# Transformer block: state-space branch, stick-breaking attention, output gates, feed-forward network

A Trainium2 kernel in Tile, and a series of changes to it. Each change is traced through the code, then its result is given.

The kernel keeps fp32 accuracy on the Tensor engine by splitting the operands of its large products into a rounded part `hi` and a residual `lo` and summing three products in `mm3`. Most weights are loaded by DMA into `raw` tiles of pool `wp` (eight slots), split into `whi` and `wlo` tiles (four slots each), and multiplied into eight PSUM banks created once. Most intermediate tiles live in 53 numbered single-slot tags, which `get` and `put` hand out while the code is traced; `bk` hands out PSUM banks in the same way. The feed-forward part multiplies pairs of column blocks by a scheme with seven products, in a loop over `dp` with 10 trips. The framework derives the semaphore waits that the data needs from the recorded reads and writes, and `prio` chooses which ready instruction is preferred.

## The inputs

The reference program's inputs, by name, type and shape:

~~~text
x: float32 [1, 512, 1024]
c: float32 [1, 1024]
w_ada: float32 [1, 1024, 6144]
b_ada: float32 [1, 6144]
w_in: float32 [1, 1024, 4096]
w_sb_up: float32 [1, 512, 1024]
ssm_a_re: float32 [1, 32, 64]
ssm_a_im: float32 [1, 32, 64]
ssm_log_dt: float32 [1, 32]
ssm_b_re: float32 [1, 32, 64, 16]
ssm_b_im: float32 [1, 32, 64, 16]
ssm_c_re: float32 [1, 32, 16, 64]
ssm_c_im: float32 [1, 32, 16, 64]
ssm_d: float32 [1, 512]
w_glu: float32 [1, 512, 512]
b_glu: float32 [1, 512]
w_ssm_up: float32 [1, 512, 1024]
w_out: float32 [1, 1024, 1024]
ln1_g: float32 [1, 1024]
ln1_b: float32 [1, 1024]
w_ffn_in: float32 [1, 1024, 5632]
w_ffn_out: float32 [1, 2816, 1024]
ln2_g: float32 [1, 1024]
ln2_b: float32 [1, 1024]
~~~

## The kernel

This version passes the check below. Parts that the changes do not touch are left out, as marked.

~~~python
import math
from collections import deque
from contextlib import ExitStack, contextmanager
import numpy as np
import concourse.bacc as bacc
import concourse.bass as bass
import concourse.tile as tile
from concourse import mybir
from concourse.bass_utils import run_bass_kernel_spmd
from concourse.masks import make_identity
F32 = mybir.dt.float32
F32R = mybir.dt.float32r
I32 = mybir.dt.int32
AF = mybir.ActivationFunctionType
ALU = mybir.AluOpType
P = 128
S = 512
D = 1024
KC = D // P
NT = S // P
T = 4
NQ = 16
FH = 2816
NF = FH // P
ALPHA = 2.0 ** 0.25
EPS = 1e-5
BIG = 1e30
MAGIC = 1.5 * 2.0 ** 23
def _parts(x, bits):
    out = []
    for b in bits:
        m = 2.0 ** (b - 1 - math.floor(math.log2(abs(x))))
        out.append(math.floor(x * m) / m)
        x -= out[-1]
    return out + [float(np.float32(x))]
C1, C2, C3 = _parts(2 * math.pi, (8, 10))
C23 = float(np.float32(2 * math.pi - C1))
LN2A, LN2B = _parts(math.log(2.0), (14,))
NS = 53
NRAW = 8
NHI = 4
LATER = {**{("gate", i): 1 for i in range(9, 16)}, **{("up", i): 1 for i in range(4)}, ("out", 0): 1}
GPRE = 8
KEEP = 4
CUT = 3
PL = 5
TAIL = 256
ENG, FENG = "VGVVVGVGGGGVVGGG", "GGGV"
XE, BE, ME, HE = "VVVV", "VVVV", "VVAVAAAV", "VVVVVVVV"
LAST = 6
FIRST = 2
ND = (NF - FIRST) // 2
class Slots:
    def __init__(self, things):
        self.free = deque(things)
    def get(self):
        return self.free.popleft()
    def put(self, *things):
        self.free.extend(things)
def _build(tc, I, out):
    nc = tc.nc
    V, G = nc.vector, nc.gpsimd
    tt, ts, stt = V.tensor_tensor, V.tensor_scalar, V.scalar_tensor_tensor
    act, acopy = nc.scalar.activation, nc.scalar.copy
    cnt = [0]
    def nm(s):
        cnt[0] += 1
        return f"{s}_{cnt[0]}"
    names = ["first", "feed", "ssm", "qkv", "later", "attn", "gates", "mix", "ffn"]
    streams = {n: 100000 * (i + 1) for i, n in enumerate(names)}
    @contextmanager
    def prio(name):
        old = tc.cur_priority
        tc.cur_priority = streams[name]
        yield
        streams[name] = tc.cur_priority
        tc.cur_priority = old
    sig, lns = [], []
    @contextmanager
    def after(instrs):
        with ExitStack() as st:
            for i in instrs:
                st.enter_context(tc.issue_after(i.ins))
            yield
    def exp_table(instrs):
        with after(instrs):
            return nc.scalar.preload_act_table_set("natural_log_exp_and_others")
    const = tc.alloc_tile_pool(name="const", bufs=1)
    wp = tc.alloc_tile_pool(name="wp", bufs=2)
    psp = tc.alloc_tile_pool(name="psp", bufs=1, space=bass.MemoryType.PSUM)
    def ct(shape, s, dt=F32):
        return const.tile(shape, dt, tag=s, name=s)
    hbuf = [ct([P, KC, S], f"h{i}", F32R) for i in range(2)]
    hpairs = [[h[:, k, :] for h in hbuf] for k in range(KC)]
    places = deque(range(NS))
    tiles = {}
    def get(dt=F32):
        i = places.popleft()
        ap = const.tile([P, 512], dt, tag=f"s{i}", name=nm(f"s{i}"))
        tiles[id(ap)] = (i, ap)
        return ap
    def put(*aps):
        for ap in aps:
            places.append(tiles.pop(id(ap))[0])
    banks = [psp.tile([P, 512], F32, tag=f"b{i}", name=f"b{i}") for i in range(8)]
    def load(o, i):
        return tc.keep_in_program_order(nc.sync.dma_start(out=o, in_=i))
    def mm(o, lhsT, rhs, start, stop, **kw):
        return nc.tensor.matmul(o, lhsT, rhs, start=start, stop=stop, skip_group_check=True, **kw)
    def mm3(o, a, b, start, stop):
        r = mm(o, a[0], b[0], start, False)
        mm(o, a[0], b[1], False, False)
        mm(o, a[1], b[0], False, stop)
        return r
    def sub(dst, a, b, eng=V):
        return eng.tensor_tensor(dst, a, b, ALU.subtract)
    def split(x, n=512, eng=V, keep=False):
        h, l = get(F32R), get(F32R)
        acopy(h[:, :n], x[:, :n])
        sub(l[:, :n], x[:, :n], h[:, :n], eng)
        if not keep:
            put(x)
        return h, l
    def unit(view, a, b, eng=V):
        with prio("feed"):
            raw = wp.tile([P, D], F32, tag="raw", name=nm("raw"), bufs=NRAW)
            load(raw.rearrange("p (a b) -> p a b", a=a), view)
            hi = wp.tile([P, D], F32R, tag="whi", name=nm("whi"), bufs=NHI)
            lo = wp.tile([P, D], F32R, tag="wlo", name=nm("wlo"), bufs=NHI)
            acopy(hi, raw)
            if eng is None:
                act(lo, raw, AF.Copy, scale=-1.0)
                G.dma_start(out=lo, in_=raw, accum_op=ALU.add)
            else:
                sub(lo, raw, hi, eng)
        return hi.rearrange("p (a b) -> p a b", a=a), lo.rearrange("p (a b) -> p a b", a=a)
    def slot_unit(view, a, b, eng=V):
        raw = wp.tile([P, D], F32, tag="raw", name=nm("raw"), bufs=NRAW)
        load(raw.rearrange("p (a b) -> p a b", a=a), view)
        return [split(raw[:, h * 512:(h + 1) * 512], 512, eng, keep=True) for h in range(2)]
    def bc(ap, shape, axes):
        for a in axes:
            ap = ap.unsqueeze(a)
        return ap.to_broadcast(shape)
    rows128 = lambda ap: ap.rearrange("(k p) n -> p k n", p=P)
    w_in, w_glu, w_up, w_sb = rows128(I["w_in"]), rows128(I["w_glu"]), rows128(I["w_ssm_up"]), rows128(I["w_sb_up"])
    w_o, w_f, w_d, w_ada = rows128(I["w_out"]), rows128(I["w_ffn_in"]), rows128(I["w_ffn_out"]), rows128(I["w_ada"])
    cv = ct([P, KC], "cv")
    bfm = ct([P, 48], "bfm")
    xs = [[get(), get()] for _ in range(NT)]
    spar_, sbc_ = get(), [get(), get()]
    spar = spar_[:, 0:64]
    with prio("first"):
        for i in range(NT):
            for j in range(2):
                load(xs[i][j], I["x"][i * P:(i + 1) * P, j * 512:(j + 1) * 512])
            if i == 1:
                load(cv, I["c_t"])
# ... lines 159 to 175 left out
    act(ca, cv, AF.Exp, scale=-1.0)
    V.tensor_scalar_add(ca, ca, 1.0)
    V.reciprocal(ca, ca)
    V.tensor_mul(ca, ca, cv)
    V.tensor_copy(caz[:, :, 0:1], ca.unsqueeze(2))
    for j in (1, 4):
        V.tensor_scalar_add(bfm[:, j * 8:j * 8 + 8], bfm[:, j * 8:j * 8 + 8], 1.0)
    bview = bfm.rearrange("p (j k) -> p j k", j=6)
    def ada_acc(dst, src, n, init=None):
        m = D // n
        for k in range(KC):
            if k % m == 0:
                raw = wp.tile([P, D], F32, tag="raw", name=nm("ra"), bufs=NRAW).rearrange("p (k n) -> p k n", k=m)
                load(raw, src[:, k:k + m, :])
            r_ = raw[:, k % m, :]
            if k == 0 and init is None:
                ts(dst, r_, ca[:, 0:1], None, ALU.mult)
            else:
                stt(dst, r_, ca[:, k:k + 1], init if k == 0 else dst, ALU.mult, ALU.add)
    def ada_gate(j, i, dst):
        col = j * D + i * 256
        G.memset(dst, 0.0)
        load(dst[0:1, :], I["b_ada"][0:1, col:col + 256])
        ada_acc(dst, w_ada[:, :, col:col + 256], 256, dst)
    def ada_gate_pe(j, i, dst):
        col = j * D + i * 256
        G.memset(dst, 0.0)
        load(dst[0:1, :], I["b_ada"][0:1, col:col + 256])
        o = bk.get()
        for k0 in (0, 4):
            raw = wp.tile([P, D], F32, tag="raw", name=nm("ra"), bufs=NRAW).rearrange("p (k n) -> p k n", k=4)
            load(raw, w_ada[:, k0:k0 + 4, col:col + 256])
            for g in range(4):
                mm(o[32 * g:32 * g + 32, 0:256], caz[:, k0 + g, :], raw[:, g, :], k0 == 0, k0 == 4, tile_position=(0, 32 * g))
        tt(dst, o[:, 0:256], dst, ALU.add)
        bk.put(o)
    def bcast(name):
        g = []
        for i in range(2):
            x_ = get()
            load(x_, I[name][0:1, i * 512:(i + 1) * 512].partition_broadcast(P))
            g.append(x_)
        return g
    def norm_stats(halves, pre=()):
        st = wp.tile([P, 4, 6], F32, tag="st", name=nm("st"), bufs=4)
        mv = wp.tile([P, 4], F32, tag="mv", name=nm("mv"), bufs=8)
        for i, x in enumerate(halves):
            V.bn_stats(st[:, i, :], x)
        V.bn_aggr(mv[:, 0:2], st[:, 0:len(halves)].rearrange("p a b -> p (a b)"))
        with after(pre):
            act(mv[:, 2:3], mv[:, 1:2], AF.Ln, bias=eps_c)
            lns.append(act(mv[:, 2:3], mv[:, 2:3], AF.Exp, scale=-0.5))
        stt(mv[:, 3:4], mv[:, 0:1], -1.0, mv[:, 2:3], ALU.mult, ALU.mult)
        return mv[:, 0:1], mv[:, 2:3], mv[:, 3:4]
    def cols(slot, widths):
        o, r = 0, []
        for w in widths:
            r.append(slot[:, o:o + w])
            o += w
        assert o <= 512
        return r
    with prio("first"):
        stats = [norm_stats(x) for x in xs]
        for j in range(2):
            for i in range(NT):
                mu, rstd, nmr = stats[i]
                if j:
                    act(xs[i][j], xs[i][j], AF.Identity, bias=nmr, scale=rstd)
                else:
                    ts(xs[i][j], xs[i][j], mu, rstd, ALU.subtract, ALU.mult)
        pu, pq = banks[0:4], banks[4:6]
        hT = hpairs
    mods = {}
    ws_ = {}
    def prep(kc):
        with prio("first"):
            if kc < 2 or kc % 2 == 0:
                n = 1 if kc < 2 else 2
                raws = {}
                kk = KC // n
                for m in range(2):
                    for k in range(0, KC, kk):
                        raw = wp.tile([P, D], F32, tag=("whi", "wlo")[m], name=nm("wa"), bufs=NHI)
                        raws[k, m] = raw.rearrange("p (k n) -> p k n", n=n * P)
                for k in range(0, KC, step := kk // 2 if n == 1 else kk):
                    for m in range(2):
                        k1 = k - k % kk
                        load(raws[k1, m][:, k - k1:k - k1 + step], w_ada[:, k:k + step, m * D + kc * P:m * D + (kc + n) * P])
                pa = banks[6]
                nk = KC * n // 2
                for k in range(nk):
                    for g in range(4):
                        k_ = k if n == 2 else (g % 2) * nk + k
                        r = k_ % kk
                        mm(pa[32 * g:32 * g + 32, 0:P], caz[:, k_, :], raws[k_ - r, g // 2][:, r, g % n * P:g % n * P + P],
                           k == 0, k == nk - 1, tile_position=(0, 32 * g))
                ac = get()
# ... lines 273 to 282 left out
            wr, wq = get(), get()
            load(wr, w_in[:, kc, 1536:2048])
            load(wq[:, 0:256], w_in[:, kc, 0:256])
            if kc == PL:
                for i in range(2):
                    load(sbc_[i].rearrange("p (a b) -> p a b", a=2),
                         I["ssm_bc"][:, 2 * i:2 * i + 2].rearrange("p a q c -> p a (q c)"))
            wu_ = split(wr, eng=G)
            wq_ = split(wq, 256)
            tp = banks[7]
# ... lines 293 to 305 left out
    def ramp(kc):
        if kc + 1 < KC:
            prep(kc + 1)
        with prio("first"):
            (wu_, wq_), h = ws_.pop(kc), hT[kc]
            f, l = kc == 0, kc == KC - 1
            for m in range(T):
                tok = [a.rearrange("p (j l) -> p l j", l=T)[:, m, :] for a in h]
                mm3(pu[m], tok, wu_, f, l)
            for m in range(2):
                mm3(pq[m], [a[:, m * P:(m + 1) * P] for a in wq_], h, f, l)
            put(*wu_, *wq_)
# ... lines 318 to 320 left out
    def rounded(e, n, x, by, less=0.0):
        e.tensor_scalar(n, x, by, less, ALU.mult, ALU.subtract)
        e.tensor_scalar(n, n, MAGIC, MAGIC, ALU.add, ALU.subtract)
    def reduce_angle(e, p_, n, parts, less=0.125):
        rounded(e, n, p_, 1.0 / (2 * math.pi), less)
        for c in parts:
            e.scalar_tensor_tensor(p_, n, -c, p_, ALU.mult, ALU.add)
# ... lines 328 to 341 left out
    def sincos(sn, cs, a):
        for o, b in ((sn, nhpi_c), (cs, zero_c)):
            act(o, a, AF.Abs, bias=b)
            sins.append(act(o, o, AF.Sin, scale=-1.0, bias=hpi_c))
# ... lines 346 to 426 left out
    def fbank():
        fcnt[0] += 1
        return banks[6 + fcnt[0] % 2]
    def fm_one(view, h, K=KC, o=None, eng=V):
        w = unit(view, K, P, eng) if K == KC else view
        o = fbank() if o is None else o
        for kc in range(K):
            mm3(o, [x[:, kc, :] for x in w], h[kc], kc == 0, kc == K - 1)
        return o
    qT, kT, vT = ([get() for _ in range(4)] for _ in range(3))
    gm_acc, sf_acc = [], []
    gpre = [get() for _ in range(GPRE)]
    gs, gb = [], []
    def evac_q(p_, i, dst, scale):
        with prio("feed"):
            act(dst[i], p_, AF.Copy, scale=scale)
    U = [get() for _ in range(4)]
    with prio("first"):
        for l in range(T):
            for s in range(4):
# ... lines 447 to 452 left out
    sA, sB = slice(0, 64), slice(64, 128)
    def cmul_part(dst, x, y, z, w, op, nl, eng=V):
        a_, b_ = get(), get()
        a, b = (x_[:, :64 * nl].rearrange("p (q l c) -> p q l c", q=4, l=nl) for x_ in (a_, b_))
        eng.tensor_tensor(a, x, y, ALU.mult)
        eng.tensor_tensor(b, z, w, ALU.mult)
        eng.tensor_tensor(dst[sA][..., 0, :], a[sA], b[sA], op)
        eng.tensor_tensor(dst[sB][..., 1, :], a[sB], b[sB], op)
        put(a_, b_)
    def ssm_slice(s):
# ... lines 463 to 473 left out
        LT = []
# ... lines 475 to 479 left out
            acopy(LT[i], pt)
            bk.put(pt)
        pt = bk.get()
        for q in range(4):
            nc.tensor.transpose(pt[:, q * P:(q + 1) * P], U[s][:, q * P:(q + 1) * P], ident)
        UT = get()
        acopy(UT, pt)
        bk.put(pt)
        put(U[s])
        shc = [P, 4, 5, 16]
        ce = []
        for i in range(2):
            x_ = wp.tile([P, D], F32, tag="raw", name=nm("ce"), bufs=NRAW)[:, 0:640]
            G.memset(x_, 0.0)
            ce.append(x_.rearrange("p (q l g c) -> p q l g c", q=4, l=5, g=2))
        l5 = [bc(x[:, q4, 0:5], shc, [3]) for x in (lre, lim, nre, nim)]
        cr_, ci_ = bc(c_re[:, q4], shc, [2]), bc(c_im[:, q4], shc, [2])
        cmul_part(ce[0], l5[0], cr_, l5[1], ci_, ALU.subtract, 5, G)
        cmul_part(ce[1], l5[3], cr_, l5[2], ci_, ALU.add, 5, G)
        pd = bk.get()
        bb = [get(), get()]
        for i in range(2):
            acopy(bb[i].rearrange("p (q l c) -> p q l c", q=4, l=T),
                  bc(bl[i][:, :, T - 1].rearrange("p q g c -> p q (g c)"), [P, 4, T, 32], [2]))
        put(*bl_)
        for q in range(4):
            for i in range(2):
                mm(pd[:, q * P:(q + 1) * P], bb[i][:, q * P:(q + 1) * P],
                   ce[i][:, q, 0:T].rearrange("p l g c -> p (l g c)"), i == 0 and q == 0, i == 1)
        put(*bb)
        Dm = get()
# ... lines 511 to 548 left out
        py = bk.get()
        for q in range(4):
            qs = slice(q * P, (q + 1) * P)
            mm(py[:, qs], xr[:, qs], ce[0][:, q, 1:5].rearrange("p l g c -> p (l g c)"), q == 0, False)
            mm(py[:, qs], xi[:, qs], ce[1][:, q, 1:5].rearrange("p l g c -> p (l g c)"), False, False)
            mm(py[:, qs], UT[:, qs], Dm[:, qs], False, True)
        put(xr, xi, UT, Dm)
        y_ = get()
        acopy(y_.rearrange("p (l q c) -> p l q c", l=T, q=4), py.rearrange("p (q l c) -> p l q c", q=4, l=T))
        bk.put(py)
        return y_
    def qk_tile(i):
        o = fm_one(w_in[:, :, 256 + P * i:256 + P + P * i], hT, eng=None)
        if i < 2:
            evac_q(o, 2 + i, qT, 0.125)
        else:
            evac_q(o, i - 2, kT, 1.0)
    def v_tiles(i):
        us = [unit(w_in[:, k:k + 4, 1024 + 256 * i:1280 + 256 * i], 4, 256, None) for k in (0, 4)]
        for m2 in range(2):
            o = fbank()
            for m in range(2):
                tk = slice((2 * m2 + m) * P, (2 * m2 + m + 1) * P)
                for kc in range(KC):
                    mm3(o[:, m * 256:(m + 1) * 256], [a[:, tk] for a in hT[kc]],
                        [x[:, kc % 4, :] for x in us[kc // 4]], kc == 0 and m == 0, kc == KC - 1)
            with prio("feed"):
                for h in range(2):
                    acopy(vT[2 * i + h].rearrange("p (k c) -> p k c", k=NT)[:, 2 * m2:2 * m2 + 2, :],
                          o.rearrange("p (m c) -> p m c", m=2)[:, :, h * P:(h + 1) * P])
    def gate_w(i):
        col = (3072, 2048)[i // 8] + P * (i % 8)
        return w_in[:, :, col:col + P]
    glu_w = [w_glu[:, :, 128 * m:128 * m + 256] for m in (0, 2)]
    up_w = [[w[:, :, 256 * i:256 * i + 256] for w in (w_up, w_sb)] for i in range(4)]
    def gate_tile(i, eng):
        lst = (gs, gb)[i // 8]
        o = fm_one(gate_w(i), hT, eng=eng)
        with prio("feed"):
            g = gpre.pop(0) if gpre else get()
            acopy(g, o)
        lst.append(g)
    with prio("ssm"):
        ys = []
    dense = [lambda i=i: qk_tile(i) for i in range(6)] + [lambda i=i: v_tiles(i) for i in range(2)]
    for s in range(4):
        with prio("ssm"):
            ys.append(ssm_slice(s))
        with prio("qkv"):
            for f in dense[2 * s:2 * s + 2]:
                f()
    put(spar_, *sbc_, *spp)
    HALVES = [(0, [(384, [(0, 0, 256), (1, 256, 128)])]),
              (256, [(512, [(0, 0, 256), (1, 256, 256)]), (384, [(2, 0, 256), (3, 256, 128)])])]
    HEAD = slice(0, 64), slice(64, 128)
    attnT = []
    last_exp = []
    def half_head(a, q_, k_, kl, vs, at, q0, layout, Z):
        rows = HEAD[a]
        q2_, k2_ = q_[a], k_[a]
        first = lambda kb: max(q0, kb * P)
        loc = {kb: (i, o, w) for i, (n, bl) in enumerate(layout) for kb, o, w in bl}
        kbs = sorted(loc)
        for kb in kbs:
            i, o, w = loc[kb]
            ks, qs = slice(kb * P, kb * P + P), slice(first(kb), q0 + 256)
            oz = Z[i][:, o:o + w]
            mm(oz, k2_[:, ks], q2_[:, qs], o == 0, False)
            mm(oz, kl[a][:, ks], q2_[:, qs], False, False)
        twice = lambda x: x.unsqueeze(1).to_broadcast([P, 2, x.shape[-1]])
        blocks = [z.rearrange("p (b c) -> p b c", c=256) for z in Z]
        mm(blocks[-1][:, :, 0:P], bigI, twice(negtri), False, False)
        L = []
        for i, (n, bl) in enumerate(layout):
            e = get()
            ef = e[:, :n]
            ts(ef, Z[i][:, :n], 40.0, None, ALU.min)
            act(ef, ef, AF.Exp)
            act(ef, ef, AF.Ln, bias=one_c)
            tt(ef, Z[i][:, :n], ef, ALU.max)
            L.append(split(e, n))
        for i, (n, bl) in enumerate(layout):
            for l in L[i]:
                mm(Z[i][:, :n], negtri, l[:, :n], False, False)
        for p_ in range(2):
            last = L[-1][p_]
            if len(Z) > 1:
                mm(Z[0][:, 0:256], negones, L[0][p_][:, 256:512], False, False)
                mm(blocks[0], negones, twice(last[:, 0:256]), False, False)
                mm(blocks[0][:, :, P:256], negones, twice(last[:, 256:384]), False, p_ == 1)
            mm(Z[-1][:, P:256], negones, last[:, 256:384], False, p_ == 1)
        for l in L:
            put(*l)
        W = []
# ... lines 643 to 647 left out
        for kb in kbs:
            i, o, w = loc[kb]
            vt = vs[a][:, kb * P:(kb + 1) * P]
            for p_ in range(2):
                mm(pa[:, first(kb) - q0:], vt, W[i][p_][:, o:o + w], kb == 0 and p_ == 0, kb == kbs[-1] and p_ == 1)
        for w in W:
            put(*w)
# ... lines 655 to 658 left out
    def later(at):
        with prio("later"):
            for _ in range(LATER.get(at, 0)):
                i = len(pieces)
                pieces.append(at)
                if i % 2 == 0:
                    (gm_acc if i < 4 else sf_acc).append(get())
                if i < 4:
                    ada_gate(2, i, gm_acc[i // 2][:, i % 2 * 256:i % 2 * 256 + 256])
                    continue
                j = i - 4
                ada_acc(sf_acc[j // 2][:, j % 2 * 256:j % 2 * 256 + 256], w_ada[:, :, 3 * D + j * 256:3 * D + j * 256 + 256], 256)
    with prio("attn"):
        exp_table(sins)
    for hp in range(4):
        with prio("attn"):
            at = get()
            q_, k_, kl = ([get(F32R), get(F32R)] for _ in range(3))
            for a in range(2):
                r, r2 = HEAD[a], HEAD[1 - a]
                acopy(q_[a][r, :], qT[hp][r, :])
                sub(q_[a][r2, :], qT[hp][r, :], q_[a][r, :])
                acopy(k_[a][r, :], kT[hp][r, :])
                acopy(k_[a][r2, :], kT[hp][r, :])
# ... lines 683 to 718 left out
    def sigmoid(o, i, **kw):
        with after(gelus + crit):
            sig.append(act(o, i, AF.Sigmoid, **kw))
# ... lines 722 to 768 left out
    with prio("mix"):
# ... lines 770 to 778 left out
        def proj(blocks):
            for i in blocks:
                po[i] = [bk.get(), bk.get()]
                xr[i] = [get(), get()]
                for h in range(2):
                    load(xr[i][h], I["x"][i * P:(i + 1) * P, h * 512:(h + 1) * 512])
                G.tensor_scalar(xr[i][1], xr[i][1], ALPHA, None, ALU.mult)
            for k in range(KC):
                view, eng = w_o[:, k:k + 1, :], (V, G)[ENG[k + 8 * (blocks[0] // 2)] == "G"]
                if k >= KEEP:
                    wo[k] = [[x[:, 0, h * 512:(h + 1) * 512] for x in w] for w in [unit(view, 1, D, eng)] for h in range(2)]
                elif k not in wo:
                    wo[k] = slot_unit(view, 1, D, eng)
                later(("out", blocks[0] // 2 * 8 + k))
            cut = KC - CUT
# ... lines 794 to 799 left out
        def ln1_block(i):
            tk = slice(i * P, (i + 1) * P)
            z = []
            for h in range(2):
                p_ = po[i][h]
                z_ = get()
                tt(z_, p_, gmx[h], ALU.mult)
                bk.put(p_)
                if h:
                    (V, G)[XE[i] == "G"].tensor_tensor(z_, xr[i][h], z_, ALU.add)
                else:
                    stt(z_, xr[i][h], ALPHA, z_, ALU.mult, ALU.add)
                put(xr[i][h])
                z.append(z_)
            mu, rstd, nmr = norm_stats(z, [pre])
            act(z[1], z[1], AF.Identity, bias=nmr, scale=rstd)
            tt(z[1], z[1], l1g[1], ALU.mult)
            (V, G)[BE[i] == "G"].tensor_tensor(z[1], z[1], l1b[1], ALU.add)
            stt(z[0], z[0], mu, l1g[0], ALU.subtract, ALU.mult)
            stt(z[0], z[0], rstd, l1b[0], ALU.mult, ALU.add)
            x1.append(z)
            mu, rstd, nmr = norm_stats(z, [pre])
            for h in range(2):
                n1 = get()
                if h:
                    act(n1, z[h], AF.Identity, bias=nmr, scale=rstd)
                else:
                    ts(n1, z[h], rstd, nmr, ALU.mult, ALU.add)
                tp = bk.get()
                for k in range(4):
                    nc.tensor.transpose(tp[:, k * P:(k + 1) * P], n1[:, k * P:(k + 1) * P], ident)
                for k in range(4):
                    kc = 4 * h + k
                    ks = slice(k * P, (k + 1) * P)
                    if ME[2 * i + h] == "V":
                        ts(n1[:, ks], tp[:, ks], sfx[:, 1, kc:kc + 1], sfx[:, 0, kc:kc + 1], ALU.mult, ALU.add)
                    else:
                        act(n1[:, ks], tp[:, ks], AF.Identity, bias=sfx[:, 0, kc:kc + 1], scale=sfx[:, 1, kc:kc + 1])
                bk.put(tp)
                src = n1.rearrange("p (k n) -> p k n", k=4)
                hi, lo = (x[:, 4 * h:4 * h + 4, tk] for x in hbuf)
                acopy(hi, src)
                sub(lo, src, hi, (V, G)[HE[2 * i + h] == "G"])
                hf[h, i] = n1
        proj([0, 1])
        ps = bk.get()
        for j in range(16):
            mm(ps[:, j:j + 1], sf_acc[j // 4][:, j % 4 * P:j % 4 * P + P], ones[:, 0:1], j == 0, True)
        sfx = ct([P, 2, KC], "sfx")
        tt(sfx, ps[:, 0:16].rearrange("p (j k) -> p j k", j=2), bview[:, 3:5, :], ALU.add)
        bk.put(ps)
        put(*sf_acc)
        proj([2, 3])
        for x in mg2:
            put(*x)
        for k in range(KEEP):
            for x in wo[k]:
                put(*x)
        for i in range(NT):
            with prio("first"):
                ln1_block(i)
        put(*l1g, *l1b)
    with prio("ffn"):
        first, wx = [], []
        for i in range(FIRST):
            for c in (0, FH):
                view = w_f[:, :, c + P * i:c + P * i + P]
                if len(first) < 2:
                    w = unit(view, KC, P, (V, G)[FENG[len(first)] == "G"])
                    w = [[x[:, k, :] for x in w] for k in range(KC)]
                else:
                    pair = slot_unit(view, KC, P, (V, G)[FENG[len(first)] == "G"])
                    wx += pair
                    w = [[x[:, k % 4 * P:k % 4 * P + P] for x in pair[k // 4]] for k in range(KC)]
                first.append(w)
        part = [get() for _ in range(FIRST)]
        def first_half(n0):
            ts_ = slice(n0, n0 + 256)
            for i in range(FIRST):
                o = bk.get()
                for c in range(2):
                    for kc in range(KC):
                        mm3(o[:, 256 * c:256 * c + 256], first[2 * i + c][kc], [x[:, ts_] for x in h2[kc]],
                            kc == 0 and c == 0, kc == KC - 1)
                g = part[i][:, ts_]
                with after(lns[-1:]):
                    act(g, o[:, 0:256], AF.Silu)
                tt(g, o[:, 256:512], g, ALU.mult)
                bk.put(o)
        half = lambda k0, n0: [[x[:, n0:n0 + 256] for x in h2[k]] for k in range(k0, k0 + 4)]
        def piece(dp, c, k0):
            with prio("feed"):
                raw = wp.tile([P, D], F32, tag="raw", name=nm("raw"), bufs=NRAW)
                col = c + P * (FIRST + 2 * dp)
                load(raw.rearrange("p (a b) -> p a b", a=4), w_f[:, k0:k0 + 4, col:col + 256])
            return raw
        def plus(x, y):
            with prio("feed"):
                r = wp.tile([P, D], F32, tag="raw", name=nm("raw"), bufs=NRAW)
                tt(r, x, y, ALU.add)
            return r
        def operand(x):
            with prio("feed"):
                hi = wp.tile([P, D], F32R, tag="whi", name=nm("whi"), bufs=NHI)
                lo = wp.tile([P, D], F32R, tag="wlo", name=nm("wlo"), bufs=NHI)
                acopy(hi, x)
                sub(lo, x, hi)
            return hi, lo
        def product(o, x, h, first):
            w = operand(x)
            for q in range(2):
                for k in range(4):
                    cs = slice(k * 256 + q * P, k * 256 + q * P + P)
                    mm3(o[:, q * 256:q * 256 + 256], [x_[:, cs] for x_ in w], h[k], first and q == 0 and k == 0, k == 3)
        def split_h(fs, scale=1.0):
            r = []
            for kp in range(2):
                h, l = get(F32R), get(F32R)
                held.extend((h, l))
                for j, f in enumerate(fs):
                    src = f.rearrange("p (k n) -> p k n", k=4)[:, 2 * kp:2 * kp + 2]
                    h_, l_ = (x.rearrange("p (k n) -> p k n", k=2)[:, :, j * P:(j + 1) * P] for x in (h, l))
                    act(h_, src, AF.Copy, scale=scale)
                    stt(l_, src, scale, h_, ALU.mult, ALU.subtract)
                r += [[x[:, k * 256:k * 256 + 256] for x in (h, l)] for k in range(2)]
            return r
        held = []
        def combine():
            hN, hM, hB, hD = [], [], [], []
            for j in range(2):
                n, m, t, u = (get() for _ in range(4))
                sub(n, hf[0, j], hf[0, j + 2])
                tt(m, hf[1, j + 2], n, ALU.add)
                sub(t, hf[1, j + 2], hf[0, j + 2])
                sub(u, m, hf[1, j])
                put(*(hf[h, i] for h in range(2) for i in (j, j + 2)))
                for l, x_ in zip((hN, hM, hB, hD), (n, m, t, u)):
                    l.append(x_)
            r = split_h(hN), split_h(hM, -1.0), split_h(hB), split_h(hD)
            put(*hN, *hM, *hB, *hD)
            return r
        dps = [{} for _ in range(ND)]
        silus = []
        def silu(x):
            with after(lns[-1:]):
                silus.append(act(x, x, AF.Silu))
        def p_x1(dp):
            d = dps[dp]
            d["a"], d["c"] = piece(dp, 0, 0), None
            d["X"], d["c1"] = bk.get(), get()
            product(d["X"], d["a"], half(0, 0), True)
            acopy(d["c1"], d["X"])
        def p_b(dp):
            d = dps[dp]
            d["b"] = piece(dp, 0, 4)
            o = bk.get()
            product(o, d["b"], half(4, 0), True)
            tt(d["c1"], o, d["c1"], ALU.add)
            bk.put(o)
            silu(d["c1"])
# ... lines 960 to 964 left out
        first_half(256)
        hN, hM, hB, hD = combine()
        for x in wx:
            put(*x)
# ... lines 969 to 972 left out
            acts.append(lambda m, h_=h_: [x[:, m * P:(m + 1) * P] for x in h_])
            spent.append(list(h_))
        for dp in range(ND):
            d, nxt = dps[dp], 2 <= dp + 1 < ND
            c_, d_ = piece(dp, FH, 0), piece(dp, FH, 4)
            s1 = plus(c_, d_)
            s2 = plus(s1, d["a"])
            product(d["X"], s2, hM, False)
            v = get()
            acopy(v, d["X"])
            y = bk.get()
            product(y, s1, hN, True)
            product(d["X"], plus(d["a"], c_), hB, False)
            w = get()
            acopy(w, d["X"])
            tt(w, y, w, ALU.add)
            if nxt:
                p_x1(dp + 1)
            product(d["X"], d_, hD, False)
            stt(d["c1"], d["X"], -1.0, d["c1"], ALU.mult, ALU.mult)
            bk.put(d["X"])
            if nxt:
                p_b(dp + 1)
            product(y, plus(s2, d["b"]), half(4, 256), False)
            tt(v, y, v, ALU.add)
            bk.put(y)
            silu(v)
            stt(v, w, -1.0, v, ALU.mult, ALU.mult)
            put(w)
            d["f"] = d["c1"], v
            if 2 <= dp < 6:
                j = dp - 2
                ada_gate_pe(5, j, gfx[j // 2][:, j % 2 * 256:j % 2 * 256 + 256])
            if dp == 6:
                for j in range(2):
                    p_ = bk.get()
                    mm(p_, ones, gfx[j], True, True)
                    act(gfx[j], p_, AF.Identity, bias=one_c)
                    bk.put(p_)
        put(*held)
        def parts(dp):
            h_ = [split(f) for f in dps[dp]["f"]]
            for q in range(2):
                acts.append(lambda m, q=q: [x[:, q * 256 + m % 2 * P:q * 256 + m % 2 * P + P] for x in h_[m // 2]])
            spent.extend([[], [x for y in h_ for x in y]])
        with after(silus[-1:]):
            for m in range(NT):
                for h in range(2):
                    act(x1[m][h], x1[m][h], AF.Copy, scale=ALPHA)
        pf = [[bk.get(), bk.get()] for i in range(NT)]
        for kc in range(NF - LAST):
            if kc == len(acts):
                parts((kc - FIRST) // 2)
            w = unit(w_d[:, kc:kc + 1, :], 1, D)
            for m in range(NT):
                for h in range(2):
                    mm3(pf[m][h], acts[kc](m),
                        [x[:, 0, h * 512:(h + 1) * 512] for x in w], kc == 0, False)
            put(*spent[kc])
        l2g, l2b = bcast("ln2_g"), bcast("ln2_b")
        order, ws = [], {}
        for kc in range(NF - LAST, NF):
# ... lines 1035 to 1083 left out
    psp.release()
    wp.release()
    const.release()
def _arrays(inputs):
# ... lines 1088 to 1090 left out
    a_re, a_im = pairs(g["ssm_a_re"][0]), pairs(g["ssm_a_im"][0])
    ldt = pairs(np.broadcast_to(g["ssm_log_dt"][0][:, None], (32, 64)))
    dsk = np.tile(g["ssm_d"][0].reshape(NQ, 32).T, (T, 1))
    bc = [pairs(g["ssm_b_re"][0]), pairs(g["ssm_b_im"][0]),
          pairs(g["ssm_c_re"][0].transpose(0, 2, 1)), pairs(g["ssm_c_im"][0].transpose(0, 2, 1))]
    return {
        "x": c(g["x"][0]),
        "c_t": c(g["c"][0].reshape(KC, P).T),
        "w_ada": c(g["w_ada"][0]),
        "b_ada": c(g["b_ada"]),
        "b_ada_t": c(g["b_ada"][0].reshape(48, P).T),
        "w_in": c(g["w_in"][0]),
        "w_sb_up": c(g["w_sb_up"][0]),
        "ssm_s": c(np.concatenate([a_re, a_im, ldt, dsk], axis=1)),
# ... lines 1105 to 1116 left out
def kernel(**inputs):
    arrays = _arrays(inputs)
    nc = bacc.Bacc("TRN2", target_bir_lowering=False, num_devices=1)
    I = {n: nc.dram_tensor(n, a.shape, mybir.dt.from_np(a.dtype), kind="ExternalInput").ap() for n, a in arrays.items()}
    out = nc.dram_tensor("out", (S, D), F32, kind="ExternalOutput").ap()
    with tile.TileContext(nc, schedule_with_timeline_sim=True) as tc:
        _build(tc, I, out)
    r = run_bass_kernel_spmd(nc, [arrays], core_ids=[0])
    return r.results[0]["out"].reshape(1, S, D)
~~~

## The check

Each version is built for the chip and then run in the instruction-level simulator with its race detector on. The run must end, and the outputs must be finite and agree with the reference within bounds. A version can fail by a data race (a PSUM bank conflict among them), a semaphore race, a deadlock, NaN or inf, wrong values, a read of memory that it has not written, or a refusal by the build. The simulator fills memory that was never written with NaN and refuses most reads of bytes that still belong to an earlier tile. Tile gives a tile its slot at its first write; tiles of one tag take their slots in the order in which the code first writes them, while other ready work may be reordered; a deadlock over slots is found when the kernel is built.

## Change 1, to the kernel above

~~~diff
--- before.py
+++ after.py
@@ -103,6 +103,11 @@
         for ap in aps:
             places.append(tiles.pop(id(ap))[0])
     banks = [psp.tile([P, 512], F32, tag=f"b{i}", name=f"b{i}") for i in range(8)]
+    pieces_of = {"w": deque(range(4)), "ra": deque([4, 5]), "ce": deque([6, 7])}
+    def piece_of(kind, name):
+        i = pieces_of[kind][0]
+        pieces_of[kind].rotate(-1)
+        return wp.tile([P, D], F32, tag=f"raw{i}", name=nm(name), bufs=1)
     def load(o, i):
         return tc.keep_in_program_order(nc.sync.dma_start(out=o, in_=i))
     def mm(o, lhsT, rhs, start, stop, **kw):
@@ -123,7 +128,7 @@
         return h, l
     def unit(view, a, b, eng=V):
         with prio("feed"):
-            raw = wp.tile([P, D], F32, tag="raw", name=nm("raw"), bufs=NRAW)
+            raw = piece_of("w", "raw")
             load(raw.rearrange("p (a b) -> p a b", a=a), view)
             hi = wp.tile([P, D], F32R, tag="whi", name=nm("whi"), bufs=NHI)
             lo = wp.tile([P, D], F32R, tag="wlo", name=nm("wlo"), bufs=NHI)
@@ -135,7 +140,7 @@
                 sub(lo, raw, hi, eng)
         return hi.rearrange("p (a b) -> p a b", a=a), lo.rearrange("p (a b) -> p a b", a=a)
     def slot_unit(view, a, b, eng=V):
-        raw = wp.tile([P, D], F32, tag="raw", name=nm("raw"), bufs=NRAW)
+        raw = piece_of("w", "raw")
         load(raw.rearrange("p (a b) -> p a b", a=a), view)
         return [split(raw[:, h * 512:(h + 1) * 512], 512, eng, keep=True) for h in range(2)]
     def bc(ap, shape, axes):
@@ -185,7 +190,7 @@
         m = D // n
         for k in range(KC):
             if k % m == 0:
-                raw = wp.tile([P, D], F32, tag="raw", name=nm("ra"), bufs=NRAW).rearrange("p (k n) -> p k n", k=m)
+                raw = piece_of("ra", "ra").rearrange("p (k n) -> p k n", k=m)
                 load(raw, src[:, k:k + m, :])
             r_ = raw[:, k % m, :]
             if k == 0 and init is None:
@@ -203,7 +208,7 @@
         load(dst[0:1, :], I["b_ada"][0:1, col:col + 256])
         o = bk.get()
         for k0 in (0, 4):
-            raw = wp.tile([P, D], F32, tag="raw", name=nm("ra"), bufs=NRAW).rearrange("p (k n) -> p k n", k=4)
+            raw = piece_of("ra", "ra").rearrange("p (k n) -> p k n", k=4)
             load(raw, w_ada[:, k0:k0 + 4, col:col + 256])
             for g in range(4):
                 mm(o[32 * g:32 * g + 32, 0:256], caz[:, k0 + g, :], raw[:, g, :], k0 == 0, k0 == 4, tile_position=(0, 32 * g))
@@ -489,7 +494,7 @@
         shc = [P, 4, 5, 16]
         ce = []
         for i in range(2):
-            x_ = wp.tile([P, D], F32, tag="raw", name=nm("ce"), bufs=NRAW)[:, 0:640]
+            x_ = piece_of("ce", "ce")[:, 0:640]
             G.memset(x_, 0.0)
             ce.append(x_.rearrange("p (q l g c) -> p q l g c", q=4, l=5, g=2))
         l5 = [bc(x[:, q4, 0:5], shc, [3]) for x in (lre, lim, nre, nim)]
@@ -598,6 +603,7 @@
             for f in dense[2 * s:2 * s + 2]:
                 f()
     put(spar_, *sbc_, *spp)
+    pieces_of["w"].extend([6, 7])
     HALVES = [(0, [(384, [(0, 0, 256), (1, 256, 128)])]),
               (256, [(512, [(0, 0, 256), (1, 256, 256)]), (384, [(2, 0, 256), (3, 256, 128)])])]
     HEAD = slice(0, 64), slice(64, 128)
@@ -859,6 +865,7 @@
             with prio("first"):
                 ln1_block(i)
         put(*l1g, *l1b)
+    pieces_of["w"] = pieces_of["ra"] = deque(range(NRAW))
     with prio("ffn"):
         first, wx = [], []
         for i in range(FIRST):
@@ -889,13 +896,13 @@
         half = lambda k0, n0: [[x[:, n0:n0 + 256] for x in h2[k]] for k in range(k0, k0 + 4)]
         def piece(dp, c, k0):
             with prio("feed"):
-                raw = wp.tile([P, D], F32, tag="raw", name=nm("raw"), bufs=NRAW)
+                raw = piece_of("w", "raw")
                 col = c + P * (FIRST + 2 * dp)
                 load(raw.rearrange("p (a b) -> p a b", a=4), w_f[:, k0:k0 + 4, col:col + 256])
             return raw
         def plus(x, y):
             with prio("feed"):
-                r = wp.tile([P, D], F32, tag="raw", name=nm("raw"), bufs=NRAW)
+                r = piece_of("w", "raw")
                 tt(r, x, y, ALU.add)
             return r
         def operand(x):
~~~

The change replaces the shared `raw` tag by eight single-buffer tags that `piece_of` hands out in rotation, in three groups at first and in one ring of eight for the feed-forward part. Two things are to be checked: whether each `plus` writes a piece other than those it or a later step reads, `d["a"]` included, and whether `ada_acc` and `ce` can live on two pieces each.

`FIRST` is 2, so two `unit` and two `slot_unit` calls take pieces 0 to 3 of `deque(range(NRAW))`. The loop calls `p_x1(dp + 1)` and `p_b(dp + 1)` only where `2 <= dp + 1`, so at `dp` 0 both `dps[0]` and `dps[1]` already hold an `a` and a `b`. These are pieces 4 to 7. `p_b` adds to the `d["c1"]` that `p_x1` sets, so an `a` comes first, and `dp` 0 is needed before `dp` 1: `raw4` holds `d["a"]` of `dp` 0.

In `dp` 0, `c_`, `d_`, `s1` and `s2` take pieces 0 to 3, and `plus(d["a"], c_)` takes `raw4`. With `bufs=1` its `tt` may write only after the last reader of `d["a"]`. That reader is this same `tt`. The instruction waits for itself, and the build cannot order it.

`ada_acc` and `ce` do hold. A call with `n` 256 takes two pieces, each read by four `ts` or `stt` lines that stand before the next call's load. The `ce` tiles of one slice are read inside its own `ssm_slice`, ahead of the next slice's `G.memset(x_, 0.0)`.

Verdict: it deadlocks.

Result: the version deadlocked.

~~~text
DeadlockException: Deadlock detected!
Tile raw_784_4878 (needed by I-4879, InstDMACopy from kernel.py::112) is waiting for a slot of tag 'raw6' of pool 'wp' (bufs=1); all of that tag's slots are held by raw_732_4481.
Tile raw_775_4783 (needed by I-4784, InstTensorTensor from kernel.py::906) is waiting for a slot of tag 'raw4' of pool 'wp' (bufs=1); all of that tag's slots are held by raw_724_4417.
Tile raw_781_4845 (needed by I-4846, InstTensorTensor from kernel.py::906) is waiting for a slot of tag 'raw5' of pool 'wp' (bufs=1); all of that tag's slots are held by raw_728_4449.
If the tiles on a line above must be live at the same time, raise bufs= for their tag or give some of them another tag.
  line 1129, in kernel: with tile.TileContext(nc, schedule_with_timeline_sim=True) as tc:
~~~

## Change 2, to the kernel above

~~~diff
--- before.py
+++ after.py
@@ -103,6 +103,20 @@
         for ap in aps:
             places.append(tiles.pop(id(ap))[0])
     banks = [psp.tile([P, 512], F32, tag=f"b{i}", name=f"b{i}") for i in range(8)]
+    pieces_of = {"w": deque(range(4)), "ra": deque([4, 5]), "ce": deque([6, 7])}
+    def piece_of(kind, name):
+        i = pieces_of[kind][0]
+        pieces_of[kind].rotate(-1)
+        return wp.tile([P, D], F32, tag=f"raw{i}", name=nm(name), bufs=1)
+    held_raw = {}
+    def raw_get():
+        i = raws.popleft()
+        x = wp.tile([P, D], F32, tag=f"raw{i}", name=nm("raw"), bufs=1)
+        held_raw[id(x)] = i, x
+        return x
+    def raw_put(*xs):
+        for x in xs:
+            raws.append(held_raw.pop(id(x))[0])
     def load(o, i):
         return tc.keep_in_program_order(nc.sync.dma_start(out=o, in_=i))
     def mm(o, lhsT, rhs, start, stop, **kw):
@@ -123,7 +137,7 @@
         return h, l
     def unit(view, a, b, eng=V):
         with prio("feed"):
-            raw = wp.tile([P, D], F32, tag="raw", name=nm("raw"), bufs=NRAW)
+            raw = piece_of("w", "raw")
             load(raw.rearrange("p (a b) -> p a b", a=a), view)
             hi = wp.tile([P, D], F32R, tag="whi", name=nm("whi"), bufs=NHI)
             lo = wp.tile([P, D], F32R, tag="wlo", name=nm("wlo"), bufs=NHI)
@@ -135,7 +149,7 @@
                 sub(lo, raw, hi, eng)
         return hi.rearrange("p (a b) -> p a b", a=a), lo.rearrange("p (a b) -> p a b", a=a)
     def slot_unit(view, a, b, eng=V):
-        raw = wp.tile([P, D], F32, tag="raw", name=nm("raw"), bufs=NRAW)
+        raw = piece_of("w", "raw")
         load(raw.rearrange("p (a b) -> p a b", a=a), view)
         return [split(raw[:, h * 512:(h + 1) * 512], 512, eng, keep=True) for h in range(2)]
     def bc(ap, shape, axes):
@@ -185,7 +199,7 @@
         m = D // n
         for k in range(KC):
             if k % m == 0:
-                raw = wp.tile([P, D], F32, tag="raw", name=nm("ra"), bufs=NRAW).rearrange("p (k n) -> p k n", k=m)
+                raw = piece_of("ra", "ra").rearrange("p (k n) -> p k n", k=m)
                 load(raw, src[:, k:k + m, :])
             r_ = raw[:, k % m, :]
             if k == 0 and init is None:
@@ -203,7 +217,7 @@
         load(dst[0:1, :], I["b_ada"][0:1, col:col + 256])
         o = bk.get()
         for k0 in (0, 4):
-            raw = wp.tile([P, D], F32, tag="raw", name=nm("ra"), bufs=NRAW).rearrange("p (k n) -> p k n", k=4)
+            raw = piece_of("ra", "ra").rearrange("p (k n) -> p k n", k=4)
             load(raw, w_ada[:, k0:k0 + 4, col:col + 256])
             for g in range(4):
                 mm(o[32 * g:32 * g + 32, 0:256], caz[:, k0 + g, :], raw[:, g, :], k0 == 0, k0 == 4, tile_position=(0, 32 * g))
@@ -489,7 +503,7 @@
         shc = [P, 4, 5, 16]
         ce = []
         for i in range(2):
-            x_ = wp.tile([P, D], F32, tag="raw", name=nm("ce"), bufs=NRAW)[:, 0:640]
+            x_ = piece_of("ce", "ce")[:, 0:640]
             G.memset(x_, 0.0)
             ce.append(x_.rearrange("p (q l g c) -> p q l g c", q=4, l=5, g=2))
         l5 = [bc(x[:, q4, 0:5], shc, [3]) for x in (lre, lim, nre, nim)]
@@ -598,6 +612,7 @@
             for f in dense[2 * s:2 * s + 2]:
                 f()
     put(spar_, *sbc_, *spp)
+    pieces_of["w"].extend([6, 7])
     HALVES = [(0, [(384, [(0, 0, 256), (1, 256, 128)])]),
               (256, [(512, [(0, 0, 256), (1, 256, 256)]), (384, [(2, 0, 256), (3, 256, 128)])])]
     HEAD = slice(0, 64), slice(64, 128)
@@ -859,6 +874,7 @@
             with prio("first"):
                 ln1_block(i)
         put(*l1g, *l1b)
+    pieces_of["w"] = pieces_of["ra"] = deque(range(NRAW))
     with prio("ffn"):
         first, wx = [], []
         for i in range(FIRST):
@@ -889,13 +905,13 @@
         half = lambda k0, n0: [[x[:, n0:n0 + 256] for x in h2[k]] for k in range(k0, k0 + 4)]
         def piece(dp, c, k0):
             with prio("feed"):
-                raw = wp.tile([P, D], F32, tag="raw", name=nm("raw"), bufs=NRAW)
+                raw = piece_of("w", "raw")
                 col = c + P * (FIRST + 2 * dp)
                 load(raw.rearrange("p (a b) -> p a b", a=4), w_f[:, k0:k0 + 4, col:col + 256])
             return raw
         def plus(x, y):
             with prio("feed"):
-                r = wp.tile([P, D], F32, tag="raw", name=nm("raw"), bufs=NRAW)
+                r = piece_of("w", "raw")
                 tt(r, x, y, ALU.add)
             return r
         def operand(x):
~~~

The change hands out the `raw` buffers through `piece_of` as eight single-buffer tags in rotation, and defines `raw_get` and `raw_put` without calling them. Two things are to be checked: whether the undefined name `raws` stays unread throughout the build, and whether the ring of eight returns to the piece of `d["a"]` or `d["b"]` only after its last reader in the `dp` loop.

The undefined `raws` is named only inside `raw_get` and `raw_put`. Python looks the name up when a body runs, and `unit`, `slot_unit`, `ada_acc`, `ada_gate_pe`, `piece` and `plus` all call `piece_of`. The missing name is never read, so this place holds.

After `deque(range(NRAW))` the four first weights take pieces 0 to 3. The loop prefetches only where `2 <= dp + 1`, so the `a` and `b` of `dps[0]` and `dps[1]` are taken before it, as pieces 4 to 7. An `a` leads, that of the `dp` needed first, since `p_b` needs the `d["c1"]` of `p_x1`: `raw4` is `d["a"]` of `dp` 0. `c_`, `d_`, `s1`, `s2` bring the ring through 0 to 3 and back to 4.

The next taker is `plus(d["a"], c_)`. Its output needs the one slot of `raw4`, the slot is released after the last read of `d["a"]`, and that read is made by this very addition. The circle has one instruction and no exit. The following `plus(s2, d["b"])` comes to `raw5`, also a prefetched piece still to be read; it stands later in the code.

Verdict: it deadlocks.

Result: the version deadlocked.

~~~text
DeadlockException: Deadlock detected!
Tile raw_784_4878 (needed by I-4879, InstDMACopy from kernel.py::121) is waiting for a slot of tag 'raw6' of pool 'wp' (bufs=1); all of that tag's slots are held by raw_732_4481.
Tile raw_775_4783 (needed by I-4784, InstTensorTensor from kernel.py::915) is waiting for a slot of tag 'raw4' of pool 'wp' (bufs=1); all of that tag's slots are held by raw_724_4417.
Tile raw_781_4845 (needed by I-4846, InstTensorTensor from kernel.py::915) is waiting for a slot of tag 'raw5' of pool 'wp' (bufs=1); all of that tag's slots are held by raw_728_4449.
If the tiles on a line above must be live at the same time, raise bufs= for their tag or give some of them another tag.
  line 1138, in kernel: with tile.TileContext(nc, schedule_with_timeline_sim=True) as tc:
~~~

## Change 3, to the kernel above

~~~diff
--- before.py
+++ after.py
@@ -103,6 +103,11 @@
         for ap in aps:
             places.append(tiles.pop(id(ap))[0])
     banks = [psp.tile([P, 512], F32, tag=f"b{i}", name=f"b{i}") for i in range(8)]
+    pieces_of = {"w": deque(range(4)), "ra": deque([4, 5]), "ce": deque([6, 7])}
+    def piece_of(kind, name):
+        i = pieces_of[kind][0]
+        pieces_of[kind].rotate(-1)
+        return wp.tile([P, D], F32, tag=f"raw{i}", name=nm(name), bufs=1)
     def load(o, i):
         return tc.keep_in_program_order(nc.sync.dma_start(out=o, in_=i))
     def mm(o, lhsT, rhs, start, stop, **kw):
@@ -123,7 +128,7 @@
         return h, l
     def unit(view, a, b, eng=V):
         with prio("feed"):
-            raw = wp.tile([P, D], F32, tag="raw", name=nm("raw"), bufs=NRAW)
+            raw = piece_of("w", "raw")
             load(raw.rearrange("p (a b) -> p a b", a=a), view)
             hi = wp.tile([P, D], F32R, tag="whi", name=nm("whi"), bufs=NHI)
             lo = wp.tile([P, D], F32R, tag="wlo", name=nm("wlo"), bufs=NHI)
@@ -135,7 +140,7 @@
                 sub(lo, raw, hi, eng)
         return hi.rearrange("p (a b) -> p a b", a=a), lo.rearrange("p (a b) -> p a b", a=a)
     def slot_unit(view, a, b, eng=V):
-        raw = wp.tile([P, D], F32, tag="raw", name=nm("raw"), bufs=NRAW)
+        raw = piece_of("w", "raw")
         load(raw.rearrange("p (a b) -> p a b", a=a), view)
         return [split(raw[:, h * 512:(h + 1) * 512], 512, eng, keep=True) for h in range(2)]
     def bc(ap, shape, axes):
@@ -185,7 +190,7 @@
         m = D // n
         for k in range(KC):
             if k % m == 0:
-                raw = wp.tile([P, D], F32, tag="raw", name=nm("ra"), bufs=NRAW).rearrange("p (k n) -> p k n", k=m)
+                raw = piece_of("ra", "ra").rearrange("p (k n) -> p k n", k=m)
                 load(raw, src[:, k:k + m, :])
             r_ = raw[:, k % m, :]
             if k == 0 and init is None:
@@ -203,7 +208,7 @@
         load(dst[0:1, :], I["b_ada"][0:1, col:col + 256])
         o = bk.get()
         for k0 in (0, 4):
-            raw = wp.tile([P, D], F32, tag="raw", name=nm("ra"), bufs=NRAW).rearrange("p (k n) -> p k n", k=4)
+            raw = piece_of("ra", "ra").rearrange("p (k n) -> p k n", k=4)
             load(raw, w_ada[:, k0:k0 + 4, col:col + 256])
             for g in range(4):
                 mm(o[32 * g:32 * g + 32, 0:256], caz[:, k0 + g, :], raw[:, g, :], k0 == 0, k0 == 4, tile_position=(0, 32 * g))
@@ -489,7 +494,7 @@
         shc = [P, 4, 5, 16]
         ce = []
         for i in range(2):
-            x_ = wp.tile([P, D], F32, tag="raw", name=nm("ce"), bufs=NRAW)[:, 0:640]
+            x_ = piece_of("ce", "ce")[:, 0:640]
             G.memset(x_, 0.0)
             ce.append(x_.rearrange("p (q l g c) -> p q l g c", q=4, l=5, g=2))
         l5 = [bc(x[:, q4, 0:5], shc, [3]) for x in (lre, lim, nre, nim)]
@@ -598,6 +603,7 @@
             for f in dense[2 * s:2 * s + 2]:
                 f()
     put(spar_, *sbc_, *spp)
+    pieces_of["w"].extend([6, 7])
     HALVES = [(0, [(384, [(0, 0, 256), (1, 256, 128)])]),
               (256, [(512, [(0, 0, 256), (1, 256, 256)]), (384, [(2, 0, 256), (3, 256, 128)])])]
     HEAD = slice(0, 64), slice(64, 128)
@@ -873,6 +879,7 @@
                     w = [[x[:, k % 4 * P:k % 4 * P + P] for x in pair[k // 4]] for k in range(KC)]
                 first.append(w)
         part = [get() for _ in range(FIRST)]
+        raws = deque([4, 5, *pieces_of["w"]])
         def first_half(n0):
             ts_ = slice(n0, n0 + 256)
             for i in range(FIRST):
@@ -889,13 +896,13 @@
         half = lambda k0, n0: [[x[:, n0:n0 + 256] for x in h2[k]] for k in range(k0, k0 + 4)]
         def piece(dp, c, k0):
             with prio("feed"):
-                raw = wp.tile([P, D], F32, tag="raw", name=nm("raw"), bufs=NRAW)
+                raw = piece_of("w", "raw")
                 col = c + P * (FIRST + 2 * dp)
                 load(raw.rearrange("p (a b) -> p a b", a=4), w_f[:, k0:k0 + 4, col:col + 256])
             return raw
         def plus(x, y):
             with prio("feed"):
-                r = wp.tile([P, D], F32, tag="raw", name=nm("raw"), bufs=NRAW)
+                r = piece_of("w", "raw")
                 tt(r, x, y, ALU.add)
             return r
         def operand(x):
~~~

The change splits the `raw` tag into single-buffer tags rotated by `piece_of`, keeps six for weights, `piece` and `plus` and two for `ada_acc` and `ada_gate_pe`, and defines an unused `raws`. Two things are to be checked: whether six pieces in rotation cover everything live across the `dp` loop, `d["a"]` and `d["b"]` included, and whether `raw4` and `raw5` suffice for `ada_gate_pe`.

After `pieces_of["w"].extend([6, 7])` the ring "w" has six pieces: 0 to 3, 6 and 7. The loop calls `p_x1(dp + 1)` and `p_b(dp + 1)` only where `2 <= dp + 1`, so on entry the `a` and `b` of `dps[0]` and `dps[1]` are already held. That is four pieces, all to be read again. `c_` and `d_` of `dp` 0 take the other two. The seventh take, `s1 = plus(c_, d_)`, therefore returns to the first of the four. This is the `d["a"]` of `dp` 0, because `dp` 0 is needed first and `p_b` adds to the `d["c1"]` that `p_x1` sets.

With `bufs=1`, `s1` may be written only when every reader of `d["a"]` has run. One of them is `s2 = plus(s1, d["a"])`, which reads `s1`. So `s1` waits for `s2` and `s2` waits for `s1`: two additions, one slot, no order.

`ada_gate_pe` is not the cause. Each call takes `raw4` and `raw5` once, and for these slots the next call's loads wait only for matmuls of the call before. The list `raws` holds bare integers and takes no slot.

Verdict: it deadlocks.

Result: the version deadlocked.

~~~text
DeadlockException: Deadlock detected!
Tile raw_775_4783 (needed by I-4784, InstTensorTensor from kernel.py::906) is waiting for a slot of tag 'raw0' of pool 'wp' (bufs=1); all of that tag's slots are held by raw_732_4481.
Tile raw_784_4878 (needed by I-4879, InstDMACopy from kernel.py::112) is waiting for a slot of tag 'raw6' of pool 'wp' (bufs=1); all of that tag's slots are held by raw_766_4717.
Tile raw_768_4721 (needed by I-4722, InstTensorTensor from kernel.py::906) is waiting for a slot of tag 'raw2' of pool 'wp' (bufs=1); all of that tag's slots are held by raw_724_4417.
If the tiles on a line above must be live at the same time, raise bufs= for their tag or give some of them another tag.
  line 1129, in kernel: with tile.TileContext(nc, schedule_with_timeline_sim=True) as tc:
~~~

## Change 4, to the kernel above

~~~diff
--- before.py
+++ after.py
@@ -46,7 +46,7 @@
 PL = 5
 TAIL = 256
 ENG, FENG = "VGVVVGVGGGGVVGGG", "GGGV"
-XE, BE, ME, HE = "VVVV", "VVVV", "VVAVAAAV", "VVVVVVVV"
+XE, BE, ME, HE = "GVGG", "VVVV", "VVAVAAAV", "GGVGGGVV"
 LAST = 6
 FIRST = 2
 ND = (NF - FIRST) // 2
~~~

The change moves some of the residual additions and low-part subtractions of `ln1_block` from the Vector engine to GpSimd through the strings `XE` and `HE`. Two things are to be checked: whether every operand of the moved instructions, `xr[i][h]`, `z_`, `src`, `hi` and `lo`, lies in SBUF, and whether `lo` in `hbuf` is complete before the feed-forward matmuls read it.

`XE` is indexed by `i` and is "G" for blocks 0, 2 and 3. `HE` is indexed by `2 * i + h` and is "G" at 0, 1, 3, 4 and 5. The moved addition reads `xr[i][h]` and `z_`, both from `get()`, so both are `const` tiles in SBUF. The PSUM bank `p_` has already been consumed by `tt(z_, p_, gmx[h], ALU.mult)`, which stays on the Vector engine. The moved subtraction reads `src`, a view of the `get()` tile `n1`, and `hi`, and it writes `lo`; the last two are slices of `hbuf`, also `const`. The PSUM tile `tp` is read only by the `ts` and `act` lines. GpSimd, which the Trainium skill's PSUM page bars from PSUM, meets none of it.

`lo` is written after `acopy(hi, src)`, on which the subtraction depends. `hbuf` is allocated once as two tiles, so recorded accesses connect the GpSimd write with every later matmul that reads those columns, and with the earlier matmuls that read the old contents. The semaphores follow those accesses and not the engine letter. No `get`, `put` or bank take changes.

Verdict: it passes the check.

Result: the version passed the check.

## Change 5, to the kernel above

~~~diff
--- before.py
+++ after.py
@@ -103,6 +103,20 @@
         for ap in aps:
             places.append(tiles.pop(id(ap))[0])
     banks = [psp.tile([P, 512], F32, tag=f"b{i}", name=f"b{i}") for i in range(8)]
+    pieces_of = {"w": deque(range(4)), "ra": deque([4, 5]), "ce": deque([6, 7])}
+    def piece_of(kind, name):
+        i = pieces_of[kind][0]
+        pieces_of[kind].rotate(-1)
+        return wp.tile([P, D], F32, tag=f"raw{i}", name=nm(name), bufs=1)
+    held_raw = {}
+    def raw_get():
+        i = raws.popleft()
+        x = wp.tile([P, D], F32, tag=f"raw{i}", name=nm("raw"), bufs=1)
+        held_raw[id(x)] = i, x
+        return x
+    def raw_put(*xs):
+        for x in xs:
+            raws.append(held_raw.pop(id(x))[0])
     def load(o, i):
         return tc.keep_in_program_order(nc.sync.dma_start(out=o, in_=i))
     def mm(o, lhsT, rhs, start, stop, **kw):
@@ -123,7 +137,7 @@
         return h, l
     def unit(view, a, b, eng=V):
         with prio("feed"):
-            raw = wp.tile([P, D], F32, tag="raw", name=nm("raw"), bufs=NRAW)
+            raw = piece_of("w", "raw")
             load(raw.rearrange("p (a b) -> p a b", a=a), view)
             hi = wp.tile([P, D], F32R, tag="whi", name=nm("whi"), bufs=NHI)
             lo = wp.tile([P, D], F32R, tag="wlo", name=nm("wlo"), bufs=NHI)
@@ -135,7 +149,7 @@
                 sub(lo, raw, hi, eng)
         return hi.rearrange("p (a b) -> p a b", a=a), lo.rearrange("p (a b) -> p a b", a=a)
     def slot_unit(view, a, b, eng=V):
-        raw = wp.tile([P, D], F32, tag="raw", name=nm("raw"), bufs=NRAW)
+        raw = piece_of("w", "raw")
         load(raw.rearrange("p (a b) -> p a b", a=a), view)
         return [split(raw[:, h * 512:(h + 1) * 512], 512, eng, keep=True) for h in range(2)]
     def bc(ap, shape, axes):
@@ -185,7 +199,7 @@
         m = D // n
         for k in range(KC):
             if k % m == 0:
-                raw = wp.tile([P, D], F32, tag="raw", name=nm("ra"), bufs=NRAW).rearrange("p (k n) -> p k n", k=m)
+                raw = piece_of("ra", "ra").rearrange("p (k n) -> p k n", k=m)
                 load(raw, src[:, k:k + m, :])
             r_ = raw[:, k % m, :]
             if k == 0 and init is None:
@@ -203,10 +217,12 @@
         load(dst[0:1, :], I["b_ada"][0:1, col:col + 256])
         o = bk.get()
         for k0 in (0, 4):
-            raw = wp.tile([P, D], F32, tag="raw", name=nm("ra"), bufs=NRAW).rearrange("p (k n) -> p k n", k=4)
+            r_ = raw_get()
+            raw = r_.rearrange("p (k n) -> p k n", k=4)
             load(raw, w_ada[:, k0:k0 + 4, col:col + 256])
             for g in range(4):
                 mm(o[32 * g:32 * g + 32, 0:256], caz[:, k0 + g, :], raw[:, g, :], k0 == 0, k0 == 4, tile_position=(0, 32 * g))
+            raw_put(r_)
         tt(dst, o[:, 0:256], dst, ALU.add)
         bk.put(o)
     def bcast(name):
@@ -489,7 +505,7 @@
         shc = [P, 4, 5, 16]
         ce = []
         for i in range(2):
-            x_ = wp.tile([P, D], F32, tag="raw", name=nm("ce"), bufs=NRAW)[:, 0:640]
+            x_ = piece_of("ce", "ce")[:, 0:640]
             G.memset(x_, 0.0)
             ce.append(x_.rearrange("p (q l g c) -> p q l g c", q=4, l=5, g=2))
         l5 = [bc(x[:, q4, 0:5], shc, [3]) for x in (lre, lim, nre, nim)]
@@ -598,6 +614,7 @@
             for f in dense[2 * s:2 * s + 2]:
                 f()
     put(spar_, *sbc_, *spp)
+    pieces_of["w"].extend([6, 7])
     HALVES = [(0, [(384, [(0, 0, 256), (1, 256, 128)])]),
               (256, [(512, [(0, 0, 256), (1, 256, 256)]), (384, [(2, 0, 256), (3, 256, 128)])])]
     HEAD = slice(0, 64), slice(64, 128)
@@ -873,6 +890,7 @@
                     w = [[x[:, k % 4 * P:k % 4 * P + P] for x in pair[k // 4]] for k in range(KC)]
                 first.append(w)
         part = [get() for _ in range(FIRST)]
+        raws = deque([4, 5, *pieces_of["w"]])
         def first_half(n0):
             ts_ = slice(n0, n0 + 256)
             for i in range(FIRST):
@@ -889,13 +907,13 @@
         half = lambda k0, n0: [[x[:, n0:n0 + 256] for x in h2[k]] for k in range(k0, k0 + 4)]
         def piece(dp, c, k0):
             with prio("feed"):
-                raw = wp.tile([P, D], F32, tag="raw", name=nm("raw"), bufs=NRAW)
+                raw = raw_get()
                 col = c + P * (FIRST + 2 * dp)
                 load(raw.rearrange("p (a b) -> p a b", a=4), w_f[:, k0:k0 + 4, col:col + 256])
             return raw
         def plus(x, y):
             with prio("feed"):
-                r = wp.tile([P, D], F32, tag="raw", name=nm("raw"), bufs=NRAW)
+                r = raw_get()
                 tt(r, x, y, ALU.add)
             return r
         def operand(x):
@@ -982,18 +1000,26 @@
             acopy(v, d["X"])
             y = bk.get()
             product(y, s1, hN, True)
-            product(d["X"], plus(d["a"], c_), hB, False)
+            raw_put(s1)
+            s3 = plus(d["a"], c_)
+            raw_put(d["a"], c_)
+            product(d["X"], s3, hB, False)
+            raw_put(s3)
             w = get()
             acopy(w, d["X"])
             tt(w, y, w, ALU.add)
             if nxt:
                 p_x1(dp + 1)
             product(d["X"], d_, hD, False)
+            raw_put(d_)
             stt(d["c1"], d["X"], -1.0, d["c1"], ALU.mult, ALU.mult)
             bk.put(d["X"])
             if nxt:
                 p_b(dp + 1)
-            product(y, plus(s2, d["b"]), half(4, 256), False)
+            s4 = plus(s2, d["b"])
+            raw_put(s2, d["b"])
+            product(y, s4, half(4, 256), False)
+            raw_put(s4)
             tt(v, y, v, ALU.add)
             bk.put(y)
             silu(v)
@@ -1019,6 +1045,7 @@
             for m in range(NT):
                 for h in range(2):
                     act(x1[m][h], x1[m][h], AF.Copy, scale=ALPHA)
+        pieces_of["w"] = raws
         pf = [[bk.get(), bk.get()] for i in range(NT)]
         for kc in range(NF - LAST):
             if kc == len(acts):
~~~

The change gives `raw` eight single-buffer tags, rotated by `piece_of` at first and, in the feed-forward loop, taken and returned explicitly through `raw_get` and `raw_put`. Two things are to be checked: whether `raws` always has a piece when `raw_get` is called and regains all eight before `unit` rotates over it, and whether each `raw_put` follows the last traced read of its tile.

`raws` starts with 4, 5 and the six pieces of "w", so eight. The loop prefetches only where `2 <= dp + 1`, so the `a` and `b` of `dps[0]` and `dps[1]`, four pieces, are out on entry. In `dp` 0, `c_`, `d_`, `s1` and `s2` make eight. `raw_put(s1)` leaves seven before `s3` makes eight again, and the trip ends with two out. In later trips two plus four make six, falling to three before `p_x1` and `p_b` take two. `ada_gate_pe` takes one at a time with two out. The last trip prefetches nothing, so all eight are back at `pieces_of["w"] = raws`.

`s1` is read by `s2` and by `product(y, s1, hN, True)`, and is put after both. `d["a"]` and `c_` are last read by `s3`, `d_` by the product with `hD`, and `s2` and `d["b"]` by `s4`. `s3` and `s4` are put after their products, and `r_` after its four matmuls. The pieces that `piece_of` rotates are read only within the `unit`, `slot_unit`, `ada_acc` or `ssm_slice` call that takes them. A tag's next tile therefore waits only for readers at earlier lines, and no circle can form.

Verdict: it passes the check.

Result: the version passed the check.

## Change 6, to the kernel above

~~~diff
--- before.py
+++ after.py
@@ -856,7 +856,7 @@
             for x in wo[k]:
                 put(*x)
         for i in range(NT):
-            with prio("first"):
+            with prio(("first", "feed")[i // 2]):
                 ln1_block(i)
         put(*l1g, *l1b)
     with prio("ffn"):
@@ -926,17 +926,18 @@
         held = []
         def combine():
             hN, hM, hB, hD = [], [], [], []
-            for j in range(2):
-                n, m, t, u = (get() for _ in range(4))
-                sub(n, hf[0, j], hf[0, j + 2])
-                tt(m, hf[1, j + 2], n, ALU.add)
-                sub(t, hf[1, j + 2], hf[0, j + 2])
-                sub(u, m, hf[1, j])
-                put(*(hf[h, i] for h in range(2) for i in (j, j + 2)))
-                for l, x_ in zip((hN, hM, hB, hD), (n, m, t, u)):
-                    l.append(x_)
-            r = split_h(hN), split_h(hM, -1.0), split_h(hB), split_h(hD)
-            put(*hN, *hM, *hB, *hD)
+            with prio("feed"):
+                for j in range(2):
+                    n, m, t, u = (get() for _ in range(4))
+                    sub(n, hf[0, j], hf[0, j + 2])
+                    tt(m, hf[1, j + 2], n, ALU.add)
+                    sub(t, hf[1, j + 2], hf[0, j + 2])
+                    sub(u, m, hf[1, j])
+                    put(*(hf[h, i] for h in range(2) for i in (j, j + 2)))
+                    for l, x_ in zip((hN, hM, hB, hD), (n, m, t, u)):
+                        l.append(x_)
+                r = split_h(hN), split_h(hM, -1.0), split_h(hB), split_h(hD)
+                put(*hN, *hM, *hB, *hD)
             return r
         dps = [{} for _ in range(ND)]
         silus = []
~~~

The change traces the last two `ln1_block` calls and the whole of `combine` under the `feed` priority stream in place of `first` and `ffn`. Two things are to be checked: whether slots and banks taken in the code's order can still be released when these instructions are scheduled at other priorities, and whether readers of `hbuf` and `hf` still wait for the blocks that write them.

`get` and `bk.get` choose a place or a bank while the code is traced, in code order, and `prio` changes only `tc.cur_priority`. In `ln1_block`, `bk.put(p_)` follows the `tt` that reads `p_`, `put(xr[i][h])` follows the addition, and `bk.put(tp)` follows the `ts` or `act` lines that read `tp`. In `combine`, the `hf` tiles are put after `sub(u, m, hf[1, j])`, and `hN` to `hD` after `split_h`. The next tile of a tag therefore waits only for readers at earlier lines. A bank is one tile created once, so its reuse is an ordinary dependency. A priority picks among ready instructions and cannot turn a backward wait into a forward one.

`hf[h, i] = n1` names the tile that the four `ts` or `act` lines fill. Blocks 2 and 3 write columns 256 to 511 of `hbuf`. `combine` and the feed-forward readers of these columns are traced after all four blocks, so their recorded accesses give them waits on the writers, whichever stream those stand in. `lns[-1:]` still names the last `Exp` of block 3.

Verdict: it passes the check.

Result: the version passed the check.
